# A change to a kernel

A Trainium2 kernel in raw Bass. Each change is traced through the code before it is run; then its result is given, and at the end why.

## The inputs

From the reference program:

~~~python
D_MODEL = 2048
BATCH = 1
SEQ = 256
DEPTH = 1
N_META = 16
CHUNK = 64
HG_CHUNK = 16
LEAD_PAD = CHUNK - N_META
EPS = 1e-6
NEG = -1e30
LB_FLOOR = 1e-30
HG_HEADS = 4
HG_KDIM = 128
HG_VDIM = 128
HG_KEY = HG_HEADS * HG_KDIM
HG_WIDTH = HG_HEADS * HG_VDIM
ML_HEADS = 4
ML_QK = 64
ML_V = 128
ML_QK_W = ML_HEADS * ML_QK
ML_WIDTH = ML_HEADS * ML_V
GATE_CAP = 15.0
SSM_HEADS = 16
SSM_HEADDIM = 64
SSM_WIDTH = SSM_HEADS * SSM_HEADDIM
SSM_STATE = 128
SSM_GROUPS = 4
SSM_BC = SSM_GROUPS * SSM_STATE
CONV_W = 4
CONV_CH = SSM_WIDTH + 2 * SSM_BC
D_MIX = HG_WIDTH + ML_WIDTH + SSM_WIDTH
IN_SPLITS = (HG_KEY, HG_KEY, HG_WIDTH, HG_WIDTH,
             ML_QK_W, ML_QK_W, ML_WIDTH, ML_WIDTH, ML_HEADS, ML_HEADS,
             SSM_WIDTH, CONV_CH, SSM_HEADS)
D_IN = sum(IN_SPLITS)
N_GROUPS_MOE = 4
EXPERTS_PER_GROUP = 8
N_EXPERTS = N_GROUPS_MOE * EXPERTS_PER_GROUP
TOP_K = 2
D_EXPERT = 512
MOE_BLOCK = 128
kernel_name = 'hymba_hgrn2_mlstm_ssd_hmoe'
~~~

The reference program's inputs, by name, type and shape:

~~~text
x: float32 [1, 256, 2048]
meta_tokens: float32 [16, 2048]
hg_lb_logits: float32 [1, 512]
norm_mix_w: float32 [1, 2048]
w_in: float32 [1, 2048, 6680]
hg_norm_w: float32 [1, 512]
ml_b_i: float32 [1, 4]
ml_b_f: float32 [1, 4]
ml_norm_w: float32 [1, 512]
ssm_conv_w: float32 [1, 4, 2048]
ssm_conv_b: float32 [1, 2048]
ssm_dt_bias: float32 [1, 16]
ssm_a_log: float32 [1, 16]
ssm_d: float32 [1, 16]
ssm_norm_w: float32 [1, 1024]
w_out: float32 [1, 2048, 2048]
norm_ffn_w: float32 [1, 2048]
moe_w_group: float32 [1, 2048, 4]
moe_b_group: float32 [1, 4]
moe_w_router: float32 [1, 4, 2048, 8]
moe_b_router: float32 [1, 4, 8]
moe_w1: float32 [1, 32, 2048, 512]
moe_w3: float32 [1, 32, 2048, 512]
moe_w2: float32 [1, 32, 512, 2048]
final_norm_w: float32 [2048]
~~~

## The kernel

This version passes the check below. Parts that the changes do not touch are left out, as marked.

~~~python
import numpy as np
import concourse.bass as bass
from concourse import mybir
from contextlib import ExitStack
class Steps:
    def __init__(self, eng, sem):
        self.eng, self.sem, self.n, self.reg, self.per = eng, sem, 0, None, 0
    def link(self, ins):
        ins.then_inc(self.sem, 1)
        self.n += 1
        self.eng.wait_ge(self.sem, self.n if self.reg is None else self.reg * self.per + self.n)
    def enter(self, reg, per):
        self.reg, self.per, self.before = reg, per, self.n
# ... lines 14 to 17 left out
def hymba_moe_layer(nc, x, meta_tokens, hg_lb_logits, norm_mix_w, w_in, hg_norm_w, ml_b_i, ml_b_f,
# ... lines 19 to 26 left out
    AX = mybir.AxisListType
    P = 128
    D = x.shape[2]
# ... lines 30 to 41 left out
    NE = GRP * EPG
    FE = moe_w1.shape[3]
    KF = FE // P
    NA = SEQ // P
    CAP = 32
    QR = P // CAP
# ... lines 48 to 62 left out
    COLS = [C_Z + P * t if t < HQ else P * (t - HQ) for t in TILES]
# ... lines 64 to 66 left out
    NIN, NOUT = NP_, KD
# ... lines 68 to 73 left out
    with ctx:
        def sb(name, shape, dt=f32):
            return ctx.enter_context(nc.sbuf_tensor(name, shape, dt))
        def sem(name):
            return ctx.enter_context(nc.semaphore(name))
        RING = NSLOT * SLOT
# ... lines 80 to 89 left out
        xin = ring[:, 4 * SLOT:4 * SLOT + NA * D].rearrange("p (a d) -> p a d", a=NA)
        MC = P // NM
        xmeta = ring[:, 5 * SLOT:5 * SLOT + D // MC]
# ... lines 93 to 124 left out
        ident = sb("ident", [P, P])
        ones = sb("ones", [P, T])
        before = sb("before", [P, P])
# ... lines 128 to 132 left out
        epsc = sb("epsc", [P, 1])
        fss = sb("fss", [P, NA, 4])
        frs = sb("frs", [P, NA])
# ... lines 136 to 153 left out
        gZ = sb("gZ", [NFD, T])
        gQ = hv[0:NFD, 1, 0:T]
        gL = hv[0:MLH, 2, 0:T]
        gG = sb("gG", [MLH, T])
# ... lines 158 to 164 stand in the diff
        ESLOT = 2 * SLOT
        E_AT = (2 * SLOT, 4 * SLOT, 0, RING + KD * T)
        def eslot(j):
            return big[:, E_AT[j]:E_AT[j] + ESLOT]
        def part(lo, n):
            return pflat[:, lo:lo + n]
        assert E_AT[3] + ESLOT - RING - 2 * KD * T == 3840
        h2 = big[:, RING:RING + NA * D].rearrange("p (a d) -> p a d", a=NA)
        u2 = part(3840, NA * D).rearrange("p (a d) -> p a d", a=NA)
        xs = part(7936, 512)
        xsT = part(8448, 512).rearrange("p (j g s) -> p j g s", j=4, g=QR)
        hs1 = part(8960, 512)
        ssb = part(9472, KF * CAP)
        hTb = part(9600, KF * CAP)
        hs3 = part(9792, 512)
        ysb = part(10304, 512)
        fw = part(10880, D)
        oh = part(13056, NA * CAP).rearrange("p (a s) -> p a s", a=NA)
        wo = part(13120, NA * P).rearrange("p (a c) -> p a c", a=NA)
        wT = part(13376, NA * P)
        fout = big[:, E_AT[0]:E_AT[0] + NA * D].rearrange("p (a d) -> p a d", a=NA)
        fsq = big[:, E_AT[1]:E_AT[1] + NA * D].rearrange("p (a d) -> p a d", a=NA)
# ... lines 187 to 193 left out
        io_r = sb("io_r", [P, NB * CAP])
        io_e = sb("io_e", [P, NE])
        io_c = sb("io_c", [P, NFB])
        io_b = sb("io_b", [P, NFB])
        selq = sb("selq", [P, CAP])
        cnt = sb("cnt", [P, NE])
        ss2 = sb("ss2", [P, NA, 5])
# ... lines 201 to 206 stand in the diff
        rows_d = nc.dram_tensor("gate_rows", (SSH + 2 * MLH, T), f32, kind="Internal").ap()
        LH = LV + [P, 2 * P]
        NLEV = len(LH)
        LWID = [T if h <= 8 or h == 2 * P else 2 * P for h in LH]
# ... lines 211 to 213 left out
        s = {n: sem(n) for n in (
            "iotas counted t3_ps gmax pairs ranks gmax_e ov_ready gatew_in f_done out_sem "
            "par_in routerw_in in_a in_b in_ev pool_steps "
            "ones_ready ident_ready consts act_steps conv_done params_zeroed rms_ready gate_cols_in lb_diff lb_exp "
            "alog_exp gf_ready gcols_ready li_ready fd_x fd_tanh fd_e em_t em_exp in_tile conv_acc "
            "xv_T xv_ev e_ready e_exp sq_ready sum_ready rs_ready ssm_gated hsig hg_gate hlin hln z_gate "
# ... lines 220 to 226 stand in the diff
        ).split()}
        X_IN = [sem(f"tokens_in{a}") for a in range(NA)]
        meta_in = sem("meta_in")
        ssm_rows_in = [sem(f"ssm_rows_in{j}") for j in range(3)]
        m_in = [sem(f"expert_in{j}") for j in range(4)]
        half_in = sem("second_half_in")
        further_in = sem("further_in")
        PASS = {"pe": ("xs_ps", "xT_ps", "h1_ps", "h3_ps", "hT_ps", "y_ps", "cb_ps"),
                "act": ("xs_ev", "h1_ev", "silu_ev", "ys_ev"),
                "dve": ("oh_ready", "wo_ready", "xT_ev", "h3_ev", "hT_ready", "wt_ev", "y_acc")}
        further = {k: sem(f"further_steps_{k}") for k in PASS}
        PER = {k: len(v) + (7 if k != "act" else 0) for k, v in PASS.items()}
# ... lines 239 to 242 left out
        def reached(eng, name, n, x=False, part=0, back=0):
# ... lines 244 to 246 left out
            elif name in ("cb_ps", "y_acc"):
# ... lines 248 to 265 left out
        def routing(dve, V, step):
# ... lines 267 to 270 left out
            V.tensor_reduce(ssum[:, :].unsqueeze(2), ss2[:, :, :], AX.X, ALU.add).then_inc(s["ss_sum"], 1)
            dve.wait_ge(s["rms2"], 1)
            step.link(V.reciprocal(rs2[:, :], rs2[:, :]))
            dve.wait_ge(s["lg_ready"], 1)
            for a in range(NA):
                last = V.scalar_tensor_tensor(L[:, a, :], pb[(4, 7)[a]][:, 0:LG], rs2[:, a:a + 1],
                                              brow[:, :], ALU.mult, ALU.add)
# ... lines 278 to 290 left out
            step.link(V.tensor_reduce(e8, esel.rearrange("p a g e -> p a e g"), AX.X, ALU.add))
# ... lines 292 to 299 left out
            step.link(V.scalar_tensor_tensor(ief, bc(igf, [P, NA, 2]), float(EPG), ief, ALU.mult, ALU.add))
# ... lines 301 to 304 left out
            V.tensor_tensor(chosen, OH[:, :, 0, :], OH[:, :, 1, :], ALU.add).then_inc(s["pairs"], 1)
            dve.wait_ge(s["ranks"], NA)
            step.link(V.scalar_tensor_tensor(RK[:, :, :], pb[7][:, 0:NA * NE].rearrange("p (a e) -> p a e", a=NA), 1.0,
                                             chosen, ALU.add, ALU.mult))
        def weights(dve, V, step):
# ... lines 310 to 312 left out
            step.link(V.tensor_reduce(gsum, rt_ex[:, :, 0:GRP], AX.X, ALU.add))
            step.link(V.scalar_tensor_tensor(wden, rt_ex[:, :, GRP:GRP + 1], 1.0, gsum, ALU.add, ALU.mult))
# ... lines 315 to 319 left out
            for a in range(NA):
                last = V.scalar_tensor_tensor(WE[:, a, :], OH[:, a, 1, :], w01[:, a, 1:2], WE[:, a, :],
                                              ALU.mult, ALU.add)
            step.link(last)
        AHEAD = 4
        def further_passes(V, step, i0):
            if i0 == 0:
                for b in range(1, NB):
                    last = V.tensor_scalar(F_[:, (b - 1) * NE:b * NE], cnt[:, :], float(CAP * b), None, ALU.is_gt)
                step.link(last)
                step.link(V.tensor_tensor_scan(O_, ones[:, 0:NFB], F_, 0.0, ALU.mult, ALU.add))
                step.link(V.tensor_copy(ov_n[:, :], O_[:, NFB - 1:NFB]))
                step.link(V.tensor_tensor(O_, O_, F_, ALU.subtract))
            for i in range(i0, NOV, AHEAD):
                step.link(V.scalar_tensor_tensor(S_, O_, float(i), F_, ALU.is_equal, ALU.mult))
                for q, src in enumerate((io_c, io_b)):
                    step.link(V.scalar_tensor_tensor(Sj, S_, 1.0, src[:, :], ALU.mult, ALU.mult,
                                                     accum_out=ovf[:, q, i:i + 1]))
# ... lines 338 to 343 left out
        def matrix(e, r):
            if r < 2:
                return (moe_w1, moe_w3)[r][0, bass.ds(e, 1), :, :].rearrange("e (p k) f -> p (e k f)", p=P)
            return moe_w2[0, bass.ds(e, 1), :, :].rearrange("e (p k) d -> p (e k d)", p=P)
        def rows_of(e, h):
            return moe_w2[0, e, :, :].rearrange("(p h k) d -> p h (k d)", p=P, h=2)[:, h, :]
        def columns_of(e, h):
            return moe_w2[0, e, :, :].rearrange("(p k) (h c) -> p h k c", p=P, h=2)[:, h, :, :]
        def columns(w, c):
            return w[0, :, bass.ds(c, CH)].rearrange("(k p) c -> p k c", p=P)
        @block.sync
        def _(sp):
            for a in range(NA):
                sp.dma_start(xin[:, a, :], x[0, a * P:(a + 1) * P, :]).then_inc(X_IN[a], 16)
# ... lines 358 to 365 left out
            for c in range(2, (NIN + NOUT) // 2):
# ... lines 367 to 373 left out
                w, col = (w_in, COLS[2 * c]) if 2 * c < NIN else (w_out, P * (2 * c - NIN))
                sp.dma_start(wchunk(c % 2), columns(w, col)).then_inc((s["in_a"], s["in_b"])[c % 2], 16)
                if 2 * c == NIN + 2:
                    sp.wait_ge(s["norm_done"], 1)
                    sp.dma_start(eslot(0), matrix(0, 0)).then_inc(m_in[0], 16)
                if 2 * c == NIN + 6:
                    sp.dma_start(eslot(1), matrix(0, 1)).then_inc(m_in[1], 16)
            sp.wait_ge(s["in_tile"], NIN + NOUT - 2)
            sp.dma_start(eslot(2)[:, 0:SLOT], rows_of(0, 0)).then_inc(m_in[2], 16)
            sp.wait_ge(s["in_tile"], NIN + NOUT)
            sp.dma_start(eslot(2)[:, SLOT:ESLOT], rows_of(0, 1)).then_inc(half_in, 16)
            sp.wait_ge(s["t_ps"], 4 * NA)
            sp.wait_ge(s["lg_ready"], 1)
            sp.dma_start(eslot(3), matrix(1, 0)).then_inc(m_in[3], 16)
            used = (s["h1_ps"], s["h3_ps"], s["y_ps"])
            for m in range(4, 16):
                sp.wait_ge(used[(m - 4) % 3], (m - 4) // 3 + 1)
                sp.dma_start(eslot(m % 4), matrix(m // 3, m % 3)).then_inc(m_in[m % 4], 16)
            with sp.Fori(1, 6) as i:
                for m in range(4, 16):
                    sp.wait_ge(used[(m - 4) % 3], i * 4 + ((m - 4) // 3 + 1))
                    sp.dma_start(eslot(m % 4), matrix(i * 4 + m // 3, m % 3)).then_inc(m_in[m % 4], 16)
            sp.wait_ge(s["ov_ready"], 1)
            count = sp.value_load(ov_n[0:1, 0:1], min_val=0, max_val=NOV)
            with sp.If(count > 0):
                sp.wait_ge(s["h1_ps"], BREAK + 1)
                with sp.Fori(0, count) as i:
                    e = sp.value_load(ov_e[0:1, bass.ds(i, 1)], min_val=0, max_val=NE - 1)
                    for r, name in enumerate(("y_ps", "h1_ps", "h3_ps")):
                        reached(sp, name, i + (0 if r == 0 else 1), True)
                        sp.dma_start(eslot(0), matrix(e, r)).then_inc(further_in, 16)
            reached(sp, "y_ps", count, True)
            for m in range(3 * BREAK + 4, 3 * NE - 1):
# ... lines 407 to 420 stand in the diff
            step = Steps(pool, s["pool_steps"])
            V.memset(ones[:, :], 1.0).then_inc(s["ones_ready"], 1)
            step.link(V.memset(ident[:, :], 0.0))
            V.affine_select(out=ident[:, :], in_=ident[:, :], compare_op=ALU.not_equal, fill=1.0, base=0,
# ... lines 425 to 428 left out
            step.link(V.tensor_tensor(selq[:, :], ident[:, 0:CAP], ident[:, CAP:2 * CAP], ALU.add))
            for q in range(2, QR):
                step.link(V.tensor_tensor(selq[:, :], selq[:, :], ident[:, q * CAP:(q + 1) * CAP], ALU.add))
            V.tensor_copy(gsel[:, 0:NFD], selq[:, 0:NFD])
            V.tensor_copy(gsel[:, IG0:IG0 + MLH], selq[:, NFD:NFD + MLH])
            V.tensor_tensor(sel16, selq[:, 0:NM], selq[:, NM:2 * NM], ALU.add).then_inc(s["selq_ready"], 1)
# ... lines 435 to 445 left out
            for li, h in enumerate(LV):
# ... lines 447 to 456 left out
            V.iota(io_r[:, :], pattern=[[1, NB * CAP]], base=1, channel_multiplier=0,
# ... lines 458 to 460 left out
            V.iota(io_b[:, :], pattern=[[CAP, NB - 1], [0, NE]], base=CAP, channel_multiplier=0,
# ... lines 462 to 470 left out
            for p in range(SSH // 2):
                if p >= 3:
                    pool.wait_ge(s["e_ready"], p - 2)
                spread_rows(ssm_rows[p % 3], 2 * p, 2).then_inc(ssm_rows_in[p % 3], 16)
                if p == 2:
# ... lines 476 to 481 stand in the diff
            step = Steps(act, s["act_steps"])
            act.sem_inc(s["in_ev"], 6)
            act.dma_start(par_rows[PM:PM + 16, :], norm_mix_w[0].rearrange("(r c) -> r c", c=P)).then_inc(s["mix_in"], 16)
            for c in range(MC):
                act.dma_start(xmeta[NM * c:NM * (c + 1), :],
                              meta_tokens[:, c * (D // MC):(c + 1) * (D // MC)]).then_inc(meta_in, 16)
# ... lines 488 to 498 left out
            V.activation(spare[:, 0:1], epsc[:, :], ACT.Ln)
            def row_squares(a):
                src = xin[:, a, :] if a < NA else xmeta
                act.wait_ge(X_IN[a] if a < NA else meta_in, 16 if a < NA else 16 * MC)
                junk = big[:, RING + a * D:RING + a * D + (D if a < NA else D // MC)]
                V.activation(junk, src, ACT.Square, accum_out=ss3[:, a:a + 1]).then_inc(s["sums_in"], 1)
            def token_rows(i):
                a, g = i // 4, i % 4
                act.wait_ge(s["v_ev"], i + 1)
                V.activation(hT[:, 4 * g:4 * g + 4, NM + a * P:NM + (a + 1) * P],
                             pb[i % 4][:, :].rearrange("p (k t) -> p k t", k=4), ACT.Copy).then_inc(s["x_ev"], 1)
# ... lines 510 to 512 left out
            for h in range(2):
                last = V.activation(hT[:, :, :].rearrange("p (c h) t -> p h c t", h=2)[:, h, :, 0:NM],
                                    pb[4][:, h * P:(h + 1) * P].rearrange("p (c t) -> p c t", c=MC), ACT.Copy)
# ... lines 516 to 519 left out
            step.link(V.activation(Rb[:, :], pb[6][:, 0:T], ACT.Ln, scale=1.0 / D, bias=epsc[:, 0:1]))
            V.activation(Rb[:, :], Rb[:, :], ACT.Exp, scale=-0.5).then_inc(s["rms_ready"], 1)
# ... lines 522 to 528 left out
            V.activation(gpart, pb[5][:, 0:T], ACT.Copy).then_inc(s["gate_sb"], 1)
# ... lines 530 to 533 left out
            def tile_out(u, func=ACT.Copy):
# ... lines 535 to 539 left out
            V.activation(gL[:, :], pb[6][IG0:IG0 + MLH, 0:T], ACT.Tanh, scale=1.0 / 15, bias=gcols[0:MLH, 2:3]).then_inc(
                s["li_ready"], 1)
            act.wait_ge(s["fd_x"], 1)
            V.activation(gX[0:MLH, :], gX[0:MLH, :], ACT.Tanh, scale=1.0 / 15).then_inc(s["fd_tanh"], 1)
            act.wait_ge(s["fd_x"], 2)
            step.link(V.activation(gQ[:, :], gX[:, :], ACT.Abs))
            V.activation(gQ[:, :], gQ[:, :], ACT.Exp, scale=-1.0).then_inc(s["fd_e"], 1)
            act.wait_ge(s["em_t"], 1)
            V.activation(gZ[0:MLH, :], gZ[0:MLH, :], ACT.Exp, scale=-1.0).then_inc(s["em_exp"], 1)
# ... lines 549 to 555 left out
            def v_out(c):
                a, n = c % 3, TT[c % 3][1]
                act.wait_ge(s["hv_T"], c + 1)
                V.activation((hv, mv)[c // 3][0:n, a, :], pb[(7, 7, 7, 4, 5, 4)[c]][0:n, :],
                             ACT.Copy).then_inc(s["hv_ev"], 1)
            def x_out(m):
# ... lines 562 to 564 left out
                V.activation(xv[0:n, a, part * 512:(part + 1) * 512], pb[4 + m % 4][0:n, :],
                             ACT.Copy).then_inc(s["xv_ev"], 1)
# ... lines 567 to 571 left out
            def gate_exp(h):
                act.wait_ge(s["ml_e"], h + 1)
                V.activation(E2[:, h % 2, 0:WS0 + WS1], E2[:, h % 2, 0:WS0 + WS1], ACT.Exp, scale=-1.0)
                V.activation(E2[0:TL, h % 2, WS0 + WS1:PW_], E2[0:TL, h % 2, WS0 + WS1:PW_], ACT.Exp,
                             scale=-1.0).then_inc(s["ml_exp"], 1)
# ... lines 577 to 579 left out
            def squares(made, count, src, sq):
                act.wait_ge(made, count)
                V.activation(sq, src, ACT.Square).then_inc(s["sq_ready"], 1)
            def inverse_rms(no, tiles, rs):
                for g in range(4):
                    act.wait_ge(s["sum_ready"], 4 * no + g + 1)
                    last = V.activation(rs[:, g, :], pb[4 + g][:, 0:T], ACT.Ln, scale=1.0 / (P * tiles),
                                        bias=epsc[:, 0:1])
                step.link(last)
                V.activation(rs[:, :, :], rs[:, :, :], ACT.Exp, scale=-0.5).then_inc(s["rs_ready"], 1)
# ... lines 590 to 593 left out
            V.activation(proj[:, HF:HF + 4, :], proj[:, HF:HF + 4, :], ACT.Sigmoid, scale=-1.0).then_inc(s["hsig"], 1)
# ... lines 595 to 653 left out
            act.dma_start(fw, final_norm_w.partition_broadcast(P)).then_inc(s["fw_in"], 16)
# ... lines 655 to 661 left out
            def token_squares(a, rows, sums_to, junk):
                V.activation(junk, rows, ACT.Square, accum_out=sums_to).then_inc(s["ss_sq"], 1)
            def token_copies(a, rows, k0, n):
                V.activation(u2[:, a, :].rearrange("t (c p) -> t c p", p=P)[:, :, 8 * k0:8 * (k0 + n)],
                             rows.rearrange("t (q c) -> t c q", c=KD), ACT.Copy).then_inc(s["u2_ev"], 1)
                V.activation(h2[:, a, k0 * P:(k0 + n) * P], rows, ACT.Copy).then_inc(s["t_ev"], 1)
# ... lines 668 to 676 left out
            for g in range(4):
                if g:
                    act.wait_ge(s["ss_sq"], NA * g)
                if g == 3:
                    V.activation(spare[:, 0:1], epsc[:, :], ACT.Sqrt)
# ... lines 682 to 688 left out
            act.wait_ge(s["ss_sum"], 1)
            V.activation(rs2[:, :], ssum[:, :], ACT.Sqrt, scale=1.0 / D, bias=epsc[:, 0:1]).then_inc(s["rms2"], 1)
# ... lines 691 to 695 left out
            def tokens_out(n, x=False):
                reached(act, "xs_ps", n, x)
                V.activation(xs, pb[0][:, :], ACT.Copy).then_inc(signal("xs_ev", x), 1)
            def hidden1(n, x=False):
                reached(act, "h1_ps", n, x)
                V.activation(hs1.rearrange("t (k p) -> t k p", p=P),
                             pb[2][:, :].rearrange("t (p k) -> t k p", k=KF), ACT.Copy).then_inc(signal("h1_ev", x), 1)
            def silu(n, x=False):
                reached(act, "hT_ps", n, x)
                V.activation(ssb, pb[4][:, 0:KF * CAP], ACT.Silu).then_inc(signal("silu_ev", x), 1)
            def rows_y(n, x=False):
                reached(act, "y_ps", n, x)
                V.activation(ysb, pb[5][:, :], ACT.Copy).then_inc(signal("ys_ev", x), 1)
            tokens_out(0)
            with act.Fori(0, BREAK) as i:
# ... lines 711 to 713 left out
                rows_y(i)
            hidden1(BREAK)
            silu(BREAK)
            rows_y(BREAK)
# ... lines 718 to 720 left out
            with act.If(count > 0):
                with act.Fori(0, count) as i:
# ... lines 723 to 725 left out
                    rows_y(i + 1, True)
            tokens_out(BREAK + 1)
            with act.Fori(BREAK + 1, NE - 1) as i:
                hidden1(i)
                tokens_out(i + 1)
                silu(i)
                rows_y(i)
# ... lines 733 to 763 stand in the diff
            step = Steps(dve, s["dve_steps"])
            V.memset(epsc[:, :], EPS)
            V.memset(gcols[:, :], 0.0).then_inc(s["params_zeroed"], 1)
# ... lines 767 to 784 left out
            for a in range(NA):
                V.tensor_scalar(dg[:, a, :], ident[:, :], ss3[:, a:a + 1], None, ALU.mult)
# ... lines 787 to 805 left out
            V.tensor_scalar(lb4[:, 0, :], lb4[:, 3, :], -1.0, 1.0, ALU.mult, ALU.add)
# ... lines 807 to 814 left out
            V.tensor_scalar(gX[:, :], pb[6][0:NFD, 0:T], gcols[:, 0:1], None, ALU.add).then_inc(s["fd_x"], 1)
# ... lines 816 to 818 left out
            step.link(V.tensor_scalar(gA[:, :], gQ[:, :], 2.0, None, ALU.add))
# ... lines 820 to 823 left out
            for c in (13, 11, 9, 7, 5, 3):
                step.link(V.scalar_tensor_tensor(gQ[:, :], gQ[:, :], 1.0 / c, gZ[:, :], ALU.add, ALU.mult))
            step.link(V.scalar_tensor_tensor(gQ[:, :], gQ[:, :], 1.0, gA[:, :], ALU.add, ALU.mult))
            step.link(V.tensor_scalar(gX[:, :], gX[:, :], 0.0, None, ALU.max))
            step.link(V.scalar_tensor_tensor(gA[:, :], gQ[:, :], 2.0, gX[:, :], ALU.mult, ALU.add))
            step.link(V.tensor_scalar(gQ[:, :], gA[:, :], gcols[:, 1:2], None, ALU.mult))
            step.link(V.tensor_tensor_scan(gX[:, :], ones[0:NFD, :], gQ[:, :], 0.0, ALU.mult, ALU.add))
# ... lines 831 to 833 left out
            V.tensor_tensor(gZ[0:MLH, :], gG[:, :], gX[0:MLH, :], ALU.add).then_inc(s["em_t"], 1)
# ... lines 835 to 930 left out
            def ssm_out(c):
                dve.wait_ge(s["y_ready"], c + 1)
                V.scalar_tensor_tensor(proj[:, X0 + c, :], proj[:, X0 + c, :], dcol[:, c:c + 1],
                                       pb[6 + c % 2][:, 0:T], ALU.mult, ALU.add).then_inc(s["y_ev"], 1)
# ... lines 935 to 1051 left out
            for u in range(NOUT):
                dve.wait_ge(s["in_tile"], NIN + u + 1)
                V.tensor_tensor(hT[:, u, NM:T], hT[:, u, NM:T], pb[u % 4][:, 0:SEQ], ALU.add).then_inc(s["in_ev"], 1)
# ... lines 1055 to 1067 left out
            def turned_out(n, x=False):
                reached(dve, "xT_ps", n, x)
                V.tensor_tensor(xsT, pb[0][:, :].rearrange("p (j g s) -> p j g s", j=4, g=QR),
                                nwc[:, :].rearrange("p (g j) -> p j g", g=QR).unsqueeze(3).to_broadcast(
                                    [P, 4, QR, CAP]), ALU.mult).then_inc(signal("xT_ev", x), 1)
            def hidden3(n, x=False):
                reached(dve, "h3_ps", n, x)
                V.tensor_copy(hs3.rearrange("t (k p) -> t k p", p=P),
                              pb[3][:, :].rearrange("t (p k) -> t k p", k=KF)).then_inc(signal("h3_ev", x), 1)
            def gated(n, x=False):
                reached(dve, "silu_ev", n, x)
                V.tensor_tensor(hTb, ssb, pb[4][:, KF * CAP:2 * KF * CAP], ALU.mult).then_inc(signal("hT_ready", x), 1)
            def sums(n, first=False, x=False):
                if not first:
                    reached(dve, "y_acc", n, x, part=7, back=1)
                for j in range(8):
                    a, d = j // 4, j % 4
                    reached(dve, "cb_ps", n, x, part=j)
                    V.tensor_tensor(h2[:, a, d * 512:(d + 1) * 512], h2[:, a, d * 512:(d + 1) * 512],
                                    pb[SUM_BANKS[j]][:, :], ALU.add).then_inc(signal("y_acc", x), 1)
            def spread_out(n, x=False):
                V.tensor_copy(wT, pb[4][:, 2 * KF * CAP:2 * KF * CAP + NA * P]).then_inc(signal("wt_ev", x), 1)
# ... lines 1090 to 1096 left out
            def expert(n, first=False):
# ... lines 1098 to 1102 left out
                if not first:
# ... lines 1104 to 1139 left out
            dve.wait_ge(s["y_acc"], 8 * (BREAK + 1))
            dve.sem_inc(further["dve"], PER["dve"])
            with dve.If(count > 0):
                with dve.Fori(0, count) as i:
                    e = dve.value_load(ov_e[0:1, bass.ds(i, 1)], min_val=0, max_val=NE - 1)
                    b = dve.value_load(ov_b[0:1, bass.ds(i, 1)], min_val=0, max_val=CAP * (NB - 1))
# ... lines 1146 to 1152 left out
            reached(dve, "y_acc", count, True, part=7)
# ... lines 1154 to 1160 left out
                expert(i)
            hidden3(NE - 2)
            gated(NE - 2)
            turned_out(NE - 1)
# ... lines 1165 to 1205 stand in the diff
            def product(outs, pairs, start=True, stop=True):
                n = len(pairs)
                for j, (a, b) in enumerate(pairs):
                    last = V.matmul(outs, a, b, start=start and j == 0, stop=stop and j == n - 1)
# ... lines 1210 to 1215 left out
            V.transpose(pb[5][:, 0:KD], par_rows[0:KD, :], ident[0:KD, 0:KD]).then_inc(s["mix_T"], 1)
            for i in range(8):
# ... lines 1218 to 1222 left out
                for j in range(4):
                    last = V.transpose(pb[i % 4][:, j * P:(j + 1) * P], xin[:, a, (4 * g + j) * P:(4 * g + j + 1) * P],
                                       ident[:, :])
                last.then_inc(s["x_T"], 1)
            pe.wait_ge(meta_in, 16 * MC)
            for h in range(2):
                last = V.transpose(pb[4][:, h * P:(h + 1) * P], xmeta[:, h * P:(h + 1) * P], ident[:, :])
# ... lines 1230 to 1236 left out
            def parameters():
                pe.wait_ge(s["par_in"], PAR_DMAS * 16)
                V.transpose(pb[7][:, 0:P], par_rows[:, :], ident[:, :])
                V.transpose(pb[7][:, P:P + 4], lb_rows[0:4, :], ident[0:4, 0:4]).then_inc(s["par_T"], 1)
# ... lines 1241 to 1267 left out
            def by_token(dst_bank, tile0, tiles, a):
                t, n = TT[a]
                for j in range(tiles):
                    last = V.transpose(dst_bank[0:n, j * P:(j + 1) * P], proj[:, tile0 + j, t:t + n], ident[:, :])
# ... lines 1272 to 1325 left out
            def ssm_pair(p):
# ... lines 1327 to 1329 left out
                bank = pb[6 + p % 2]
# ... lines 1331 to 1505 left out
            def up(n, slots, counts, settled=None, x=False, loaded=None, between=0):
                reached(pe, "xT_ev", n, x)
                if settled is not None:
                    pe.wait_ge(s["y_acc"], settled)
                for r in range(2):
# ... lines 1511 to 1514 left out
                    pe.wait_ge(m_in[slots[r]] if loaded is None else loaded, counts[r])
# ... lines 1516 to 1521 left out
            def turn_hidden(n, first=False, x=False):
# ... lines 1523 to 1530 left out
                for a in range(NA):
                    lo = 2 * KF * CAP + a * P
                    last = V.transpose(pb[4][:, lo:lo + P], wo[:, a, :], ident[:, :])
                last.then_inc(signal("hT_ps", x), 1)
            def down(n, slot_, count, second=None, x=False, loaded=None):
                reached(pe, "hT_ready", n, x)
                pe.wait_ge(m_in[slot_] if loaded is None else loaded, count)
                w = eslot(slot_).rearrange("p (k d) -> p k d", d=D)
                for k in range(KF):
                    if second is not None and k == 2:
                        pe.wait_ge(half_in, second)
                    for g in range(QR):
                        last = V.matmul(pb[5][CAP * g:CAP * (g + 1), :], hTb[:, k * CAP:(k + 1) * CAP],
                                        w[:, k, g * 512:(g + 1) * 512], start=k == 0, stop=k == KF - 1)
                last.then_inc(signal("y_ps", x), 1)
            def combine(n, first=False, x=False):
                reached(pe, "ys_ev", n, x)
                reached(pe, "wt_ev", n, x)
                if not first:
                    reached(pe, "y_acc", n, x, part=7, back=1)
                for j in range(8):
                    a, g = j // 4, j % 4
                    if SUM_BANKS[j] in SUM_BANKS[0:j]:
                        reached(pe, "y_acc", n, x, part=j - 5)
                    V.matmul(pb[SUM_BANKS[j]][:, :], wT[CAP * g:CAP * (g + 1), a * P:(a + 1) * P],
                             ysb[CAP * g:CAP * (g + 1), :], start=True, stop=True).then_inc(signal("cb_ps", x), 1)
            def places(e):
                return [((3 * e + r) % 4, 16 * ((3 * e + r) // 4 + 1)) for r in range(3)]
            def one(n, at, ahead=True, before=True, settled=None, second=None, first=False, between=0):
# ... lines 1560 to 1562 left out
                turn_hidden(n, first)
# ... lines 1564 to 1576 left out
            one(0, places(0), before=False, second=16, first=True)
            up(1, [places(1)[0][0], places(1)[1][0]], [places(1)[0][1], places(1)[1][1]])
# ... lines 1579 to 1581 left out
            combine(0, first=True)
            down(1, *places(1)[2])
            for n in (2, 3, 4):
                one(n, places(n), settled=8 * (n - 2) + 5)
            with pe.Fori(1, 5) as i:
                for q in range(1, 5):
                    one(i * 4 + q, [(j, i * 48 + c) for j, c in places(q)], settled=i * 32 + (8 * (q - 2) + 5))
            for n in range(BREAK - 3, BREAK + 1):
                one(n, places(n), ahead=n < BREAK, settled=8 * (n - 2) + 5)
# ... lines 1591 to 1593 left out
            with pe.If(count > 0):
                with pe.Fori(0, count) as i:
# ... lines 1596 to 1598 left out
                    reached(pe, "y_acc", n, True, part=7, back=1)
# ... lines 1600 to 1602 left out
                    combine(n, x=True)
            reached(pe, "y_acc", count, True, part=7)
            tokens(BREAK + 1)
            turn_tokens(BREAK + 1)
# ... lines 1607 to 1663 stand in the diff
_OUTS = [((1, 256, 2048), 'float32')]
def kernel(**inputs):
    import numpy as _np
    import concourse.bacc as _bacc
# ... lines 1668 to 1675 left out
    for i, (shape, dtype) in enumerate(_OUTS):
# ... lines 1677 to 1681 left out
~~~

## The check

Each version is built for the chip and then run in the instruction-level simulator with its race detector on. The run must end, and the outputs must be finite and agree with the reference within bounds. A version can fail by a data race, a semaphore race, a deadlock, NaN or inf, wrong values, a read of memory that it has not written, or a refusal by the build. The simulator fills memory that was never written with NaN and refuses most reads of bytes that still belong to an earlier tile.

## Change 1, to the kernel above

~~~diff
--- before.py
+++ after.py
@@ -158,7 +158,8 @@
         colc = sb("colc", [P, NT, 2 * NFD + MLH])
         pb = [ctx.enter_context(nc.psum_tensor(f"bank{i}", [P, 512], f32)) for i in range(8)]
         SUM_BANKS = (6, 7, 1, 2, 3, 6, 7, 1)
-        LAST_BANKS = ((0, 1, 2, 3), (6, 7, 4, 0))
+        TAIL_BANKS = (0, 6, 7, 1, 4, 5, 0, 6)
+        LAST_BANKS = (0, 6, 7, 1, 3, 4, 5, 2)
         EARLY = [(0, 0), (0, 1), (1, 0), (1, 1)]
         LATE = [(0, 2), (0, 3), (1, 2), (1, 3)]
         BREAK = 24
@@ -201,6 +202,7 @@
         rs2 = sb("rs2", [P, NA])
         ssum = sb("ssum", [P, NA])
         spare = sb("spare", [P, 2])
+        fmean = sb("fmean", [P, NA])
         ov_e = sb("ov_e", [P, NOV], i32)
         ov_b = sb("ov_b", [P, NOV], i32)
         ov_n = sb("ov_n", [P, 1], i32)
@@ -220,7 +222,7 @@
             "hv_T hv_ev lv_d lv_e ml_e ml_exp ml_o ml_abs ml_h "
             "nw_in wr_ready t_ps t_ev u2_ev ss_sq fw_in oh_ready wo_ready xs_ps xs_ev xT_ps xT_ev "
             "h1_ps h3_ps h1_ev h3_ev hT_ps silu_ev hT_ready wt_ev y_ps ys_ev cb_ps y_acc "
-            "f_sq f_g f_rs f_act f_sum f_rms ss_sum rms2 "
+            "f_sq f_g f_rs f_act f_sum f_rms f_last ss_sum rms2 "
             "mix_in mix_T mix_ev v_ev sums_in selq_ready gate_part gate_sb first_ev dve_steps x_T x_ev par_T par_ev diag_ready R_ready uT_ready g_rows g_col g_colev "
             "cb_ready cb_ev rows_out gate_rows_in floor_rows_in y_ready pt_ready y_ev lv_ps lv_w lvd_ps lv_ev ho_ps ho_ev "
             "ml_ps ml_pt norm_done lg_ready hlin_q hg_gated z_done"
@@ -407,14 +409,17 @@
                 sp.wait_ge(used[(m - 4) % 3], (m - 4) // 3 + 1)
                 sp.dma_start(eslot(m % 4), matrix(m // 3, m % 3)).then_inc(m_in[m % 4], 16)
             sp.wait_ge(s["h3_ps"], NE - 1)
-            w2 = eslot(3).rearrange("p (h k c) -> p h k c", h=2, k=KF)
-            sp.dma_start(w2[:, 0, :, :], columns_of(NE - 1, 0)).then_inc(m_in[3], 16)
-            sp.dma_start(w2[:, 1, :, :], columns_of(NE - 1, 1)).then_inc(half_in, 16)
-            for a, q, done in ((0, 0, s["f_done"]), (0, 1, s["f_act"]), (1, 0, s["f_done"]), (1, 1, s["f_act"])):
-                sp.wait_ge(done, a + 1)
-                sp.dma_start(out[0, a * P:(a + 1) * P, q * 1024:(q + 1) * 1024],
-                             fout[:, a, q * 1024:(q + 1) * 1024]).then_inc(s["out_sem"], 16)
-            sp.wait_ge(s["out_sem"], 64)
+            w2 = eslot(3).rearrange("p (k d) -> p k d", k=KF)
+            w2_rows = moe_w2[0, NE - 1, :, :].rearrange("(p k) d -> p k d", p=P)
+            sp.dma_start(w2[:, 0:2, :], w2_rows[:, 0:2, :]).then_inc(m_in[3], 16)
+            sp.dma_start(w2[:, 2, :], w2_rows[:, 2, :]).then_inc(half_in, 16)
+            sp.dma_start(w2[:, 3, :], w2_rows[:, 3, :]).then_inc(half_in, 16)
+            for a, lo, hi, done, n in ((0, 1024, 2048, s["f_done"], 1), (0, 0, 1024, s["f_act"], 1),
+                                       (1, 1024, 2048, s["f_done"], 2), (1, 512, 1024, s["f_act"], 2),
+                                       (1, 0, 512, s["f_done"], 3)):
+                sp.wait_ge(done, n)
+                sp.dma_start(out[0, a * P:(a + 1) * P, lo:hi], fout[:, a, lo:hi]).then_inc(s["out_sem"], 16)
+            sp.wait_ge(s["out_sem"], 80)
         @block.gpsimd
         def _(pool):
             V = nc.gpsimd
@@ -476,6 +481,20 @@
                     spread_rows(gate_rows, SSH, MLH).then_inc(s["gate_rows_in"], 16)
             pool.wait_ge(s["e_ready"], SSH // 2)
             spread_rows(floor_rows, SSH + MLH, MLH).then_inc(s["floor_rows_in"], 16)
+            def rest_of_mean(a, col, add):
+                V.tensor_scalar(fmean[:, a:a + 1], fss[:, a, col:col + 1], 1.0 / D, add, ALU.mult, ALU.add).then_inc(
+                    s["f_sum"], 1)
+            pool.wait_ge(s["fw_in"], 16)
+            for a in range(NA):
+                for d in range(2):
+                    pool.wait_ge(s["y_acc"], 8 * (NE - 1) + 2 * a + d + 1)
+                    V.tensor_tensor(fout[:, a, d * 512:(d + 1) * 512], h2[:, a, d * 512:(d + 1) * 512],
+                                    fw[:, d * 512:(d + 1) * 512], ALU.mult).then_inc(s["f_g"], 1)
+                pool.wait_ge(s["f_sq"], a + 1)
+                rest_of_mean(a, 0, epsc[:, 0:1])
+            pool.wait_ge(s["f_last"], 1)
+            pool.wait_ge(s["f_sum"], 2)
+            rest_of_mean(1, 2, fmean[:, 1:2])
         @block.scalar
         def _(act):
             V = nc.scalar
@@ -733,31 +752,29 @@
             hidden1(NE - 1)
             silu(NE - 1)
             V.activation(spare[:, 1:2], epsc[:, :], ACT.Sqrt)
-            def square(j, a, d):
-                act.wait_ge(s["cb_ps"], 8 * (NE - 2) + 4 + j + 1)
-                if j % 2 == 0:
-                    act.wait_ge(s["f_g"], j + 1)
-                V.activation(fsq[:, a, d * 512:(d + 1) * 512], pb[LAST_BANKS[a][d]][:, :], ACT.Square,
-                             accum_out=fss[:, a, d:d + 1]).then_inc(s["f_sq"], 1)
-            def root(a):
-                act.wait_ge(s["f_sum"], a + 1)
-                V.activation(frs[:, a:a + 1], frs[:, a:a + 1], ACT.Sqrt, scale=1.0 / D, bias=epsc[:, 0:1]).then_inc(
+            def square(a, lo, hi, col, summed):
+                act.wait_ge(s["y_acc"], 8 * (NE - 1) + summed)
+                V.activation(fsq[:, a, lo:hi], h2[:, a, lo:hi], ACT.Square,
+                             accum_out=fss[:, a, col:col + 1]).then_inc(s["f_sq"], 1)
+            def root(a, squares_done, means_done):
+                act.wait_ge(s["f_sq"], squares_done)
+                act.wait_ge(s["f_sum"], means_done)
+                V.activation(frs[:, a:a + 1], fss[:, a, 1:2], ACT.Sqrt, scale=1.0 / D, bias=fmean[:, a:a + 1]).then_inc(
                     s["f_rms"], 1)
-            def scaled(a):
+            def scaled(a, lo, weighted):
                 act.wait_ge(s["f_rs"], a + 1)
-                act.wait_ge(s["f_g"], 4 * a + 4)
-                V.activation(fout[:, a, 1024:2048], fout[:, a, 1024:2048], ACT.Copy,
+                act.wait_ge(s["f_g"], weighted)
+                V.activation(fout[:, a, lo:1024], fout[:, a, lo:1024], ACT.Copy,
                              scale=frs[:, a:a + 1]).then_inc(s["f_act"], 1)
-            for h, order in ((0, EARLY), (1, LATE)):
-                act.wait_ge(s["y_ps"], NE + h)
-                V.activation(ysb, pb[5][:, :], ACT.Copy).then_inc(s["ys_ev"], 1)
-                for j in (1, 0, 3, 2):
-                    square(4 * h + j, *order[j])
-                    if h and j == 0:
-                        root(0)
-            scaled(0)
-            root(1)
-            scaled(1)
+            rows_y(NE - 1)
+            square(0, 0, 1024, 0, 2)
+            square(1, 0, 1024, 0, 4)
+            square(0, 1024, 2048, 1, 6)
+            root(0, 3, 1)
+            square(1, 1024, 1536, 1, 7)
+            root(1, 4, 3)
+            scaled(0, 0, 2)
+            scaled(1, 512, 4)
         @block.vector
         def _(dve):
             V = nc.vector
@@ -1165,41 +1182,35 @@
             sums(NE - 3)
             spread_out(NE - 2)
             weights_hot(NE - 1, NE - 1, 0)
-            for i, (a, d) in enumerate(LATE):
-                dve.wait_ge(s["cb_ps"], 8 * (NE - 2) + i + 1)
+            for j in range(8):
+                a, d = j // 4, j % 4
+                dve.wait_ge(s["cb_ps"], 8 * (NE - 2) + j + 1)
                 V.tensor_tensor(h2[:, a, d * 512:(d + 1) * 512], h2[:, a, d * 512:(d + 1) * 512],
-                                pb[4 + i % 2][:, :], ALU.add).then_inc(s["y_acc"], 1)
+                                pb[TAIL_BANKS[j]][:, :], ALU.add).then_inc(s["y_acc"], 1)
             hidden3(NE - 1)
             gated(NE - 1)
             spread_out(NE - 1)
-            def mean(a):
-                dve.wait_ge(s["f_sq"], 4 + 2 * a + 2)
-                V.tensor_reduce(frs[:, a:a + 1], fss[:, a, :], AX.X, ALU.add).then_inc(s["f_sum"], 1)
+            dve.wait_ge(s["y_acc"], 8 * (NE - 1))
+            for j, (a, d) in enumerate(EARLY + LATE):
+                dve.wait_ge(s["cb_ps"], 8 * (NE - 1) + j + 1)
+                V.tensor_tensor(h2[:, a, d * 512:(d + 1) * 512], h2[:, a, d * 512:(d + 1) * 512],
+                                pb[LAST_BANKS[j]][:, :], ALU.add).then_inc(s["y_acc"], 1)
+            dve.wait_ge(s["y_acc"], 8 * NE)
+            V.scalar_tensor_tensor(fsq[:, 1, 1536:2048], h2[:, 1, 1536:2048], 1.0, h2[:, 1, 1536:2048], ALU.mult, ALU.mult,
+                                   accum_out=fss[:, 1, 2:3]).then_inc(s["f_last"], 1)
             def inverse(a):
                 dve.wait_ge(s["f_rms"], a + 1)
                 V.reciprocal(frs[:, a:a + 1], frs[:, a:a + 1]).then_inc(s["f_rs"], 1)
-            def weighted(j, a, d):
-                dve.wait_ge(s["cb_ps"], 8 * (NE - 2) + 4 + j + 1)
-                if j % 2:
-                    dve.wait_ge(s["f_sq"], j)
-                V.tensor_tensor(fout[:, a, d * 512:(d + 1) * 512], pb[LAST_BANKS[a][d]][:, :],
-                                fw[:, d * 512:(d + 1) * 512], ALU.mult).then_inc(s["f_g"], 1)
             def scaled(a):
                 dve.wait_ge(s["f_rs"], a + 1)
-                dve.wait_ge(s["f_g"], 4 + 2 * a + 2)
-                V.tensor_scalar(fout[:, a, 0:1024], fout[:, a, 0:1024], frs[:, a:a + 1], None, ALU.mult).then_inc(
-                    s["f_done"], 1)
+                V.scalar_tensor_tensor(fout[:, a, 1024:2048], h2[:, a, 1024:2048], frs[:, a:a + 1], fw[:, 1024:2048],
+                                       ALU.mult, ALU.mult).then_inc(s["f_done"], 1)
             dve.wait_ge(s["fw_in"], 16)
-            for h, order in ((0, EARLY), (1, LATE)):
-                for j in range(4):
-                    weighted(4 * h + j, *order[j])
-                    if h and j == 2:
-                        mean(0)
-            inverse(0)
-            scaled(0)
-            mean(1)
-            inverse(1)
-            scaled(1)
+            for a in range(NA):
+                inverse(a)
+                scaled(a)
+            dve.wait_ge(s["f_g"], 4)
+            V.tensor_scalar(fout[:, 1, 0:512], fout[:, 1, 0:512], frs[:, 1:2], None, ALU.mult).then_inc(s["f_done"], 1)
         @block.tensor
         def _(pe):
             V = nc.tensor
@@ -1607,57 +1618,38 @@
             one(BREAK + 1, places(BREAK + 1), before=False, settled=8 * (BREAK + 1))
             for n in range(BREAK + 2, NE - 1):
                 one(n, places(n), settled=8 * (n - 2) + 5, between=11 if n == NE - 2 else 0)
-            def carried(a, d):
-                V.matmul(pb[LAST_BANKS[a][d]][:, :], ident[:, :], h2[:, a, d * 512:(d + 1) * 512], start=True, stop=False)
-            def down_half(h):
-                pe.wait_ge(m_in[3] if h == 0 else half_in, places(NE - 1)[2][1] if h == 0 else 32)
-                w = eslot(3).rearrange("p (h k c) -> p h k c", h=2, k=KF)
-                for ki in range(2):
-                    for g in range(QR):
-                        k = 2 * ki + g % 2
-                        last = V.matmul(pb[5][CAP * g:CAP * (g + 1), :], hTb[:, k * CAP:(k + 1) * CAP],
-                                        w[:, h, k, (g // 2) * 512:(g // 2 + 1) * 512], start=ki == 0, stop=ki == 1)
-                last.then_inc(s["y_ps"], 1)
-            def spread(a, d):
-                q = 64 * (d % 2)
-                V.matmul(pb[LAST_BANKS[a][d]][:, :], wT[q:q + 64, a * P:(a + 1) * P], ysb[q:q + 64, :],
-                         start=False, stop=True).then_inc(s["cb_ps"], 1)
-            def spread_before(a, d, bank, first):
-                return V.matmul(pb[bank][:, :], wT[CAP * d:CAP * (d + 1), a * P:(a + 1) * P],
-                                ysb[CAP * d:CAP * (d + 1), :], start=first, stop=first)
             n = NE - 1
             up(n, [places(n)[0][0]], [places(n)[0][1]], 8 * (n - 2) + 5)
-            pe.wait_ge(s["y_acc"], 8 * (n - 1))
-            for a, d in EARLY:
-                carried(a, d)
             pe.wait_ge(s["ys_ev"], n)
             pe.wait_ge(s["wt_ev"], n)
-            for i, (a, d) in enumerate(LATE[0:2]):
-                spread_before(a, d, 4 + i, True).then_inc(s["cb_ps"], 1)
-            for a, d in EARLY:
-                spread_before(a, d, LAST_BANKS[a][d], False)
-            for i, (a, d) in enumerate(LATE[2:4]):
-                pe.wait_ge(s["y_acc"], 8 * (n - 1) + i + 1)
-                spread_before(a, d, 4 + i, True).then_inc(s["cb_ps"], 1)
+            pe.wait_ge(s["y_acc"], 8 * (n - 1))
+            for j in range(8):
+                a, g = j // 4, j % 4
+                if TAIL_BANKS[j] in TAIL_BANKS[0:j]:
+                    pe.wait_ge(s["y_acc"], 8 * (n - 1) + j - 5)
+                V.matmul(pb[TAIL_BANKS[j]][:, :], wT[CAP * g:CAP * (g + 1), a * P:(a + 1) * P],
+                         ysb[CAP * g:CAP * (g + 1), :], start=True, stop=True).then_inc(s["cb_ps"], 1)
             up(n, [None, places(n)[1][0]], [None, places(n)[1][1]])
-            pe.wait_ge(s["y_acc"], 8 * (n - 1) + 4)
+            pe.wait_ge(s["y_acc"], 8 * (n - 1) + 5)
             turn_hidden(n)
-            carried(*LATE[0])
             pe.wait_ge(s["hT_ready"], n + 1)
-            down_half(0)
-            carried(*LATE[1])
+            pe.wait_ge(s["y_acc"], 8 * (n - 1) + 6)
+            w = eslot(3).rearrange("p (k d) -> p k d", d=D)
+            for k in range(KF):
+                if k == 0:
+                    pe.wait_ge(m_in[3], places(n)[2][1])
+                if k >= 2:
+                    pe.wait_ge(half_in, 16 * k)
+                for g in range(QR):
+                    last = V.matmul(pb[5][CAP * g:CAP * (g + 1), :], hTb[:, k * CAP:(k + 1) * CAP],
+                                    w[:, k, g * 512:(g + 1) * 512], start=k == 0, stop=k == KF - 1)
+            last.then_inc(s["y_ps"], 1)
+            pe.wait_ge(s["ys_ev"], n + 1)
             pe.wait_ge(s["wt_ev"], n + 1)
-            carried(*LATE[2])
-            pe.wait_ge(s["ys_ev"], n + 1)
-            for a, d in EARLY:
-                spread(a, d)
-            down_half(1)
-            pe.wait_ge(s["f_g"], 1)
-            pe.wait_ge(s["f_sq"], 2)
-            carried(*LATE[3])
-            pe.wait_ge(s["ys_ev"], n + 2)
-            for a, d in LATE:
-                spread(a, d)
+            pe.wait_ge(s["y_acc"], 8 * n)
+            for j, (a, d) in enumerate(EARLY + LATE):
+                V.matmul(pb[LAST_BANKS[j]][:, :], wT[CAP * d:CAP * (d + 1), a * P:(a + 1) * P],
+                         ysb[CAP * d:CAP * (d + 1), :], start=True, stop=True).then_inc(s["cb_ps"], 1)
 _INS = ['x', 'meta_tokens', 'hg_lb_logits', 'norm_mix_w', 'w_in', 'hg_norm_w', 'ml_b_i', 'ml_b_f', 'ml_norm_w',
         'ssm_conv_w', 'ssm_conv_b', 'ssm_dt_bias', 'ssm_a_log', 'ssm_d', 'ssm_norm_w', 'w_out', 'norm_ffn_w',
         'moe_w_group', 'moe_b_group', 'moe_w_router', 'moe_b_router', 'moe_w1', 'moe_w3', 'moe_w2', 'final_norm_w']
~~~

### Trace

1. Hunks in order.
   - Banks: the nested `LAST_BANKS` becomes flat `(0,6,7,1,3,4,5,2)`, and `TAIL_BANKS = (0,6,7,1,4,5,0,6)` is new.
   - `fmean` is a new [P, 2] SBUF tensor.
   - `f_last` is a new semaphore.
   - SP: the last expert's w2 arrives as three row-block DMAs, one on `m_in[3]` and two on `half_in`. Output stores become five pieces, with `out_sem` reaching 80.
   - Pool: new weighting of `fout` columns 0:1024 (`f_g`) and the partial means (`f_sum`).
   - Act: squares now read `h2`, and `root` and `scaled` are rewritten.
   - DVE: tail sums, final sums, the `f_last` square, `inverse` and `scaled`.
   - PE: `carried` and the half products go; expert 30's spread, one full down product and expert 31's spread replace them.

2. Tail counts, with NE = 32 and n = 31. `sums(NE - 3)` leaves `y_acc` at 8*30 = 240, and PE waits for 240. Its eight spreads take `cb_ps` from 240 to 248. DVE waits 241..248 and raises `y_acc` to 248. The final eight matmuls wait for `y_acc` 248, and `cb_ps` and `y_acc` end at 256. The DVE tail has no wait of its own for the previous h2 additions. Is that read-modify-write unordered? Each `cb_ps` it waits for comes from a matmul issued after PE waited for 240, so the chain orders it.

3. Tail banks. j=0 uses bank 0, whose tokens were taken out before `xT_ev`, waited for by `up`. Banks 6, 7 and 1 are free at `y_acc` 240. Bank 4 is read by `spread_out(30)`, covered by `wt_ev` ≥ 31. Bank 5 is covered by `ys_ev` ≥ 31. At j=6, bank 0 returns and waits for 240+1; at j=7, bank 6 waits for 240+2. `turn_hidden` rewrites bank 4 after 245, which is j=4's read. The down product rewrites bank 5 after 246, which is j=5's read. These all close.

4. Final banks. All eight are distinct. Bank 5 waits for `ys_ev` 32. Bank 4 waits for `wt_ev` 32, whose copy follows `gated` on DVE, which waits for silu. Banks 2 and 3 were evacuated before the turned hidden rows could be made. Banks 0, 6, 7 and 1 are covered by `y_acc` 248. The eight matmuls write eight different banks, and PE's `y_acc` waits cover the earlier spreads into them, so the row-tile collision in the Trainium skill's PSUM page does not arise.

5. `wT` and `ysb` reuse. `spread_out(31)` rewrites `wT` after DVE itself waited for `cb_ps` 248, so the tail matmuls are done. `rows_y(31)` rewrites `ysb` on `y_ps`, raised after those same matmuls on PE, and matmuls complete in program order. Closed.

6. Final w2 loads. SP issues, with no wait between them:
   `w2[:, 0:2, :] ... .then_inc(m_in[3], 16)`
   `w2[:, 2, :] ... .then_inc(half_in, 16)`
   `w2[:, 3, :] ... .then_inc(half_in, 16)`.
   Slot 3 last held m = 91 (expert 30's w3), and `h3_ps` ≥ 31 frees it. `places(31)[2]` is slot 95 % 4 = 3 at 16*24 = 384, matching the single `m_in[3]` increment. `(p k)` row mapping matches `matrix(e, 2)`, and index k matches `hTb[:, k*CAP:...]`.

7. The `half_in` count. Expert 0's `rows_of(0, 1)` brought it to 16, and `second=16` was consumed long before. The new DMAs bring it to 48. PE waits `16 * k`: 32 at k=2 and 48 at k=3. Does 32 mean that row block 2 has landed? Both DMAs can be in flight together, since SP waits for nothing between them. The DMA page of the Trainium skill says a DMA's 16 increments come from separate engines, completion is not FIFO per issuing queue, and two DMAs in flight sharing a semaphore can fill one another's intermediate threshold. For example, ten increments from block 2 and six from block 3 give 16 + 16 = 32, with part of block 2 still missing. The matmuls at k=2 then read `w[:, 2, ...]` while it is being written.

8. Could some other wait hide this? Before k=2 PE has waited for `m_in[3]`, `hT_ready` and `y_acc`; none follows from block 2's completion. The k=3 wait of 48 is the total and is sound, but comes after k=2. The removed code put its two loads on different semaphores, so its 32 could only be met by one DMA. Waits such as `16 * MC` for `meta_in` differ: they demand the total of everything outstanding. The fault in step 7 stands.

9. Squares and order. Final additions go (0,0),(0,1),(1,0),(1,1),(0,2),(0,3),(1,2),(1,3). Act waits for 2, 4, 6 and 7 beyond 248, matching the ranges squared. DVE's last square (1, 1536:2048) follows its `y_acc` 256 wait and writes `fss[:, 1, 2:3]`. Columns sum to 2048 for both a: 1024+1024, and 1024+512+512. `fsq` slices of Act and DVE are disjoint.

10. Pool. `y_acc` 248 + 2a + d + 1 gives 249, 250, 251, 252, matching EARLY. Operands lie in SBUF, so there is no PSUM access by Pool. `fmean` column 1 is written by the second `rest_of_mean`, and the third waits for `f_sum` 2 and `f_last` before reading it. Values: fss0/D + eps, then + fss2/D; `root` adds fss1/D as scale and bias. Algebra is right.

11. Deadlock over the new chain? Act's `root(1, 4, 3)` needs Pool's third `f_sum`, which needs DVE's `f_last`, issued before DVE's `inverse(0)`. `root(0, 3, 1)` needs only Pool's first sum, which needs `f_sq` 1. No cycle. `fw_in` is waited for by Pool and DVE before `fw` is read.

12. Outputs. `fout` lies over slot 0, which last held m = 92, expert 30's w2; its reads end before `y_acc` 249. `f_done` 1, 2 and 3 are a=0 high, a=1 high and a=1 0:512. `f_act` 1 and 2 are a=0 0:1024 and a=1 512:1024. All 2 × 2048 columns are stored once, and five DMAs give 80.

13. Weighing. The banks, tail sums and norm chain close. The remaining fault is the intermediate wait `pe.wait_ge(half_in, 16 * k)` at k=2, with two unordered DMAs feeding one semaphore. The increments that meet 32 are ambiguous on every schedule that leaves both in flight. A data race on `w2[:, 2, :]` would be its consequence, but the ambiguous wait is met first. Forecast: the race detector refuses a semaphore race on `half_in`. The doubt is whether the detector treats same-queue DMAs as ordered, which the Trainium skill does not grant.

Verdict before the run: it fails with a semaphore race (chance of passing: 22 in 100).

### Result

The version failed with a semaphore race.

~~~text
SemaphoreRace: PE (I-6258) waits for semaphore $245 second_half_in >= 32, which can be met by SP (I-327) (incremented it to 32) and also by SP (I-328) (incremented it to 48): on hardware the wait may pass after either.
~~~

## Trying a fix

Step 7 found it: at k=2 PE (I-6258) waits for `second_half_in` >= 32, and either unordered SP load, I-327 or I-328, can supply the last increments. Only their total, 48, proves row block 2 landed, so PE must wait for it before k=2.

~~~diff
--- before.py
+++ after.py
@@ -1639,6 +1639,6 @@
                 if k == 0:
                     pe.wait_ge(m_in[3], places(n)[2][1])
-                if k >= 2:
-                    pe.wait_ge(half_in, 16 * k)
+                if k == 2:
+                    pe.wait_ge(half_in, 48)
                 for g in range(QR):
                     last = V.matmul(pb[5][CAP * g:CAP * (g + 1), :], hTb[:, k * CAP:(k + 1) * CAP],
~~~

The count 48 is expert 0's 16 plus both final loads, so neither can be missing when the wait passes, and the k=3 product needs no further wait. The three row-block loads and the new tail remain. No semaphore or space is added, and neither load depends on PE passing k=2, so no cycle arises. The remaining risk is a fault in the rewritten norm chain that the first refusal hid; the counts traced there close. Chance of passing: 86 in 100.

The patched version passed the check.

The run confirms that a wait for the total removes the ambiguity, with the outputs within bounds; the patched version was not run on a chip. The patch cures the fault but adds more order than needed: k=2 now also waits for row block 3, which gives up that overlap. So "PE must wait for it before k=2" is too strong: a separate semaphore for block 3 would also do. `columns_of` has no printed caller left.

## Why change 1 failed

The rule is that a wait on a shared semaphore proves a load has landed only when it asks for the total of all loads that may be in flight, unless the loads that it leaves out are ordered after that wait or after the completion of the loads that it counts. It comes from the Trainium skill's DMA page, which reports stale data on trn2 when two DMAs in flight share a semaphore; here the k=2 matmuls could read stale rows. Before the change, the two halves were on `m_in[3]` and `half_in`, one load each.

The trace in hindsight. Step 7 decided it, and step 8 rightly found no other wait that covers block 2. Step 11 is false where it says `root(0, 3, 1)` "needs only Pool's first sum": the code also has `act.wait_ge(s["f_sq"], squares_done)` with 3, met by Act's own three earlier squares, so its conclusion of no cycle is unharmed. The first result settles the doubt in step 13: SP's issue order did not make these loads ordered for the checker. Step 4's claim about banks 2 and 3 rests on left-out evacuation waits. The patched version passed, so the check showed no second fault.

To carry over. When several DMAs that can be in flight together share a semaphore, check that no consumer waits for an intermediate total on it. A part consumed early needs its own semaphore, or the later DMAs must be ordered after that wait or after the completion of the DMAs that it counts.
